# A change to a kernel

A Trainium2 kernel in Tile. Each change is traced through the code before it is run; then its result is given, and at the end why.

## The inputs

From the reference program:

~~~python
D_MODEL = 2048
BATCH = 1
SEQ = 256
DEPTH = 1
DEC_BATCH = 8
DEC_SEQ = 4
PAST_LEN = 2048
PAGE_SIZE = 128
MIX_WIDTH = D_MODEL
GLA_WIDTH = MIX_WIDTH // 2
HGRN_WIDTH = MIX_WIDTH - GLA_WIDTH
GLA_HEADS = 4
GLA_DK = GLA_WIDTH // 2 // GLA_HEADS
GLA_DV = GLA_WIDTH // GLA_HEADS
GLA_RANK = 16
GLA_TAU = 16.0
HGRN_EXPAND = 128
HGRN_HEADS = HGRN_WIDTH // HGRN_EXPAND
HGRN_DI = HGRN_WIDTH // HGRN_HEADS
D_FF = ((8 * D_MODEL // 3 + 255) // 256) * 256
CHUNK = 64
EPS = 1e-6
IN_SIZES = (GLA_HEADS * GLA_DK,
            GLA_HEADS * GLA_DK,
            GLA_WIDTH,
            GLA_RANK,
            GLA_WIDTH,
            HGRN_HEADS * HGRN_EXPAND,
            HGRN_HEADS * HGRN_EXPAND,
            HGRN_WIDTH,
            HGRN_WIDTH)
IN_WIDTH = sum(IN_SIZES)
kernel_name = "hymba_gla_hgrn2_macaron_step"
_drawn_inputs = setup_inputs
def setup_inputs(seed: int = 0) -> dict:
    key = jax.random.key(seed)
    ks = jax.random.split(key, 16)
    f32 = jnp.float32
    def nrm(k, shape, scale):
        return jax.random.normal(k, shape, f32) * scale
    return {
        "x_prompt": nrm(ks[0], (BATCH, SEQ, D_MODEL), 1.0),
        "x_sample": nrm(ks[1], (DEC_BATCH, DEC_SEQ, D_MODEL), 1.0),
        "state_gla": nrm(ks[2], (DEPTH, DEC_BATCH, GLA_HEADS, GLA_DK, GLA_DV), 1.0),
        "state_hgrn": nrm(ks[3], (DEPTH, DEC_BATCH, HGRN_HEADS, HGRN_EXPAND, HGRN_DI), 1.0),
        "norm_gains": 1.0 + nrm(ks[4], (DEPTH, 6, D_MODEL), 0.02),
        "ffn1_w_in": nrm(ks[5], (DEPTH, D_MODEL, 2 * D_FF), D_MODEL ** -0.5),
        "ffn1_w_out": nrm(ks[6], (DEPTH, D_FF, D_MODEL), D_FF ** -0.5),
        "ffn2_w_in": nrm(ks[7], (DEPTH, D_MODEL, 2 * D_FF), D_MODEL ** -0.5),
        "ffn2_w_out": nrm(ks[8], (DEPTH, D_FF, D_MODEL), D_FF ** -0.5),
        "mix_w_in": nrm(ks[9], (DEPTH, D_MODEL, IN_WIDTH), D_MODEL ** -0.5),
        "gla_w_gate_up": nrm(ks[10], (DEPTH, GLA_RANK, GLA_HEADS * GLA_DK), GLA_RANK ** -0.5),
        "gla_b_gate": nrm(ks[11], (DEPTH, GLA_HEADS * GLA_DK), 0.01),
        "gla_norm": 1.0 + nrm(ks[12], (DEPTH, GLA_DV), 0.02),
        "hgrn_gamma": nrm(ks[13], (DEPTH, HGRN_HEADS * HGRN_EXPAND), 0.1),
        "hgrn_norm": 1.0 + nrm(ks[14], (DEPTH, HGRN_DI), 0.02),
        "mix_w_out": nrm(ks[15], (DEPTH, MIX_WIDTH, D_MODEL), MIX_WIDTH ** -0.5),
    }
def setup_inputs(seed=0):
    import zlib
    import numpy as np
    out = dict(_drawn_inputs(seed))
    spreads = {}
    factors = {'gla_b_gate': 8.0, 'gla_norm': 5.893, 'hgrn_norm': 5.808}
    for name, (base, spread) in spreads.items():
        noise = np.random.default_rng([zlib.crc32(name.encode()), seed]).standard_normal(out[name].shape)
        drawn = base * np.exp(spread * noise) if base else spread * noise
        out[name] = __import__('jax').numpy.asarray(drawn.astype(out[name].dtype))
    for name, factor in factors.items():
        out[name] = (out[name] * factor).astype(out[name].dtype)
    return out
~~~

## The kernel

This version passes the check below. Parts that the changes do not touch are left out, as marked.

~~~python
import math
from contextlib import ExitStack
import concourse.bass as bass
import concourse.tile as tile
from concourse import mybir
from concourse.masks import make_identity
from concourse._compat import with_exitstack
F32 = mybir.dt.float32
F32R = mybir.dt.float32r
U8 = mybir.dt.uint8
AF = mybir.ActivationFunctionType
ALU = mybir.AluOpType
PSUM = bass.MemoryType.PSUM
P = 128
TP = 256
TS = 32
T = TP + TS
NB = 8
ST = 4
D = 2048
KT = D // P
DFF = 5632
CH = 512
NCH = DFF // CH
# ... lines 25 to 31 left out
class Weights:
    def __init__(self, tc, rawp, hlp):
# ... lines 34 to 37 left out
        self.behind = None
    def begin_extra(self, pool, units):
        self.extra, self.extra_units = pool, units
    def add(self, src):
        self.srcs.append(src)
# ... lines 43 to 66 left out
    def pieces(self, n):
        i = self.split
        raw = self.raws.pop(i)
# ... lines 70 to 83 left out
    def ahead(self, most=99):
        if self.behind is not None:
            ins, self.behind = self.behind, None
            with self.tc.issue_after(ins):
# ... lines 88 to 94 left out
    def next(self):
        if self.used >= self.split:
            self.ahead()
        p = self.parts.pop(self.used)
# ... lines 99 to 101 left out
def trunk_kernel(ctx, tc, x_prompt, x_sample, state_gla, state_hgrn, norm_gains, f1_in, f1_out, f2_in, f2_out,
                 mix_in, gla_up, gla_b, gla_norm, hgrn_gamma, hgrn_norm, mix_out, masks,
                 y_prompt, y_sample, sgp, shp, sgs, shs):
    nc = tc.nc
    V, S, G, PE = nc.vector, nc.scalar, nc.gpsimd, nc.tensor
    const = ctx.enter_context(tc.tile_pool(name="const", bufs=1))
    xpool = ctx.enter_context(tc.tile_pool(name="xpool", bufs=1))
    rawp = ctx.enter_context(tc.tile_pool(name="rawp", bufs=RAW_BUFS))
    hlp = ctx.enter_context(tc.tile_pool(name="hlp", bufs=HL_BUFS))
    mmp = ctx.enter_context(tc.tile_pool(name="mmp", bufs=5, space=PSUM))
    aux = ctx.enter_context(tc.tile_pool(name="aux", bufs=3, space=PSUM))
    sqp = ctx.enter_context(tc.tile_pool(name="sqp", bufs=2))
    colp = ctx.enter_context(tc.tile_pool(name="colp", bufs=2))
# ... lines 115 to 126 left out
    def act(out, in_, func, **kw):
        act_set(func)
        ins = S.activation(out, in_, func, **kw).ins
        order(ins, cur["load"])
        cur["users"].append(ins)
# ... lines 132 to 145 left out
    def ffn_ops():
        ops = [("in", 0, 1)]
        for c in range(1, NCH - 1):
            ops += [("in", c, 1), ("out", c - 1, 1)]
        return ops + [("in", NCH - 1, 1), ("out", NCH - 2, 2)]
    def ffn_units(w_in, w_out):
        for kind, c, n in ffn_ops():
            if kind == "in":
                block_units(w_in, c * CH, 0, KT)
                block_units(w_in, DFF + c * CH, 0, KT)
            else:
                for o in range(4):
                    block_units(w_out, o * 512, 4 * c, 4 * n)
    HORDER = [("hfq", 0), ("hi", 0), ("hfq", 1), ("hi", 1), ("hfq", 2), ("hfq", 3)]
    def wider(n):
        return {i for i in range(n - 44, n + 4) if i // 2 % 3 == (n + 2) // 2 % 3}
    ffn_units(f1_in[0], f1_out[0])
    mixer_start = len(W.srcs)
    mi = mix_in[0]
    for g in range(2):
        pair_units(mi, 256 * g, 512 + 256 * g, KT)
        block_units(mi, 1024 + 512 * g, 0, KT)
    for kind, g in HORDER:
        if kind == "hi":
            block_units(mi, 5136 + 512 * g, 0, KT)
        else:
            pair_units(mi, 4112 + 256 * g, 3088 + 256 * g, KT)
    for col in (2064, 2576, 6160, 6672):
        block_units(mi, col, 0, KT)
    for o in range(4):
        block_units(mix_out[0], o * 512, 0, KT)
    ffn2_start = len(W.srcs)
    ffn_units(f2_in[0], f2_out[0])
    ident = const.tile([P, P], F32, name="ident")
    make_identity(nc, ident)
    onesD = const.tile([P, P], F32, name="onesD")
    G.memset(onesD, 1.0 / D)
    epst = const.tile([P, 1], F32, name="epst")
    G.memset(epst, EPS)
    gate = const.tile([P, 3], F32, name="gate")
    prm = const.tile([P, 111], F32, name="prm")
    hg1 = const.tile([P, 2 * KT], F32, name="hg1")
# ... lines 188 to 193 stand in the diff
    x = [xpool.tile([P, T], F32, name=f"x{k}") for k in range(KT)]
    y = [xpool.tile([P, T], F32, name=f"y{k}") for k in range(KT)]
    xh = [xpool.tile([P, T], F32R, name=f"xh{k}") for k in range(KT)]
    xl = [xpool.tile([P, T], F32R, name=f"xl{k}") for k in range(KT)]
    rt = xpool.tile([P, T], F32, name="rt")
    rp = xpool.tile([P, T], F32, name="rp")
    acc = xpool.tile([P, T], F32, name="acc")
    def gain(i, k):
        return prm[:, i * KT + k:i * KT + k + 1]
    def split_to(parts, src, col):
        i1 = S.activation(parts[0], src, AF.Copy, scale=col).ins
        i2 = V.scalar_tensor_tensor(parts[1], src, col, parts[0].bitcast(F32), op0=ALU.mult, op1=ALU.subtract).ins
        return i1, i2
# ... lines 207 to 221 stand in the diff
        V.memset(xin[:, 2, :], 0.0)
        c = slice(j * TP, (j + 1) * TP)
        nc.sync.dma_start(xin[:, 0:2, :], x_prompt[0, :, c].rearrange("(t p) c -> p t c", p=P))
        nc.sync.dma_start(xin[0:TS, 2, :], x_sample[:, :, c].rearrange("b t c -> (b t) c"))
        xins.append(xin)
    load_x(0)
    W.load_row(0)
    W.load_row(1)
    load_x(1)
    W.load()
# ... lines 232 to 238 stand in the diff
            PE.matmul(ps[:, 0:P], onesD, onesD, start=True, stop=True)
    warm(7)
# ... lines 241 to 247 stand in the diff
            PE.transpose(tp[:, t * P:(t + 1) * P], xin[:, t, c], ident)
        PE.transpose(tp[:, TP:TP + P], xin[:, 2, c], ident)
        ins = split_to((xh[k], xl[k]), tp[:, 0:T], gain(0, k))
        with tc.issue_after(ins[0]), tc.issue_after(ins[1]):
            if k % 2:
# ... lines 253 to 258 stand in the diff
        with tc.issue_after(product[0]) if k >= FIRST else ExitStack():
            ins = x_tile(k)
        if k < 4:
            if k % 2 == 0:
                unit.append(W.pieces(2))
            with tc.issue_after(ins[0]), tc.issue_after(ins[1]):
                ins = next(unit[-1])
        if k % 2 == 1:
            if k >= 3:
# ... lines 268 to 275 stand in the diff
    warm(3)
    with tc.issue_after(ins[1]):
        V.tensor_scalar(hg1[:, 0:KT], prm[:, 16:32], 0.5, None, op0=ALU.mult)
        V.tensor_scalar(hg1[:, KT:], prm[:, 80:96], 0.5, None, op0=ALU.mult)
    def prm2():
        tp = auxtile("tp_prm2")
        PE.transpose(tp[:, 0:P], stage2, ident)
        V.tensor_copy(prm[:, 96:111], tp[:, 0:15])
    def lower_bounds():
        gam = prm[:, 100:108]
        V.tensor_tensor(lb, gam, gam, op=ALU.max)
        V.tensor_tensor(lb, gam, lb, op=ALU.subtract)
        act(lb, lb, AF.Exp)
        V.reciprocal(omlb, lb)
        V.tensor_tensor(omlb, lb, omlb, op=ALU.mult)
        V.tensor_tensor(lb, omlb, omlb, op=ALU.subtract)
        V.tensor_scalar(omlb, lb, -1.0, 1.0, op0=ALU.mult, op1=ALU.add)
    def sq_add(src, k, pool=0, late=KT, n=KT):
        sq = acc if k == 0 else sqp.tile([P, T], F32, name="sq", tag="sq")
        if k < late:
            ins = S.activation(sq, src, AF.Square).ins
        else:
            ins = V.tensor_tensor(sq, src, src, op=ALU.mult).ins
        if 0 < k < n:
            (G if k < pool else V).tensor_tensor(acc, acc, sq, op=ALU.add)
        return sq, ins
    def mean_cols(ms, parts, c0, c1, start):
        for i, part in enumerate(parts):
            for t, toks in enumerate(part):
                ins = PE.matmul(ms[:, c0 + t:c0 + t + 1], toks, onesD[:, 0:1], start=start and i + t == 0,
                                stop=i == len(parts) - 1, skip_group_check=True).ins
        rc = colp.tile([P, c1 - c0], F32, name="rc", tag="rc")
        act(rc, ms[:, c0:c1], AF.Sqrt, bias=epst)
        V.reciprocal(rc, rc)
        return rc, ins
    def spread(rc, name):
        ps = auxtile(name)
        for t in range(3):
            eye = ident if t < 2 else ident[:, P - TS:P]
            ins = PE.matmul(ps[:, t * P:min(t * P + P, T)], rc[:, t:t + 1].broadcast_to([P, P]), eye, start=t == 0,
                            stop=True, skip_group_check=True).ins
        return ps, ins
    def rstd(dst, part, name, tmps=None):
# ... lines 319 to 326 left out
        S.activation(t, r, AF.Square, scale=0.5 ** 0.5)
        S.activation(n, r, AF.Copy, scale=-1.0)
        V.scalar_tensor_tensor(t, ms[:, 0:T], EPS, t, op0=ALU.add, op1=ALU.mult)
        return V.scalar_tensor_tensor(dst, t, -1.5, n, op0=ALU.add, op1=ALU.mult).ins
    class PreNorm:
        def __init__(self, name, update, ahead, at):
            self.name, self.update, self.ahead, self.at, self.late = name, update, ahead, at, []
            self.tmps = None
        def tick0(self, k):
            for j in range(k + self.ahead, min(KT, k + self.ahead + 1)):
                self.split = self.update(j)
        def tick1(self, k):
            if k < 8:
                with tc.issue_after(self.split[0]), tc.issue_after(self.split[1]):
                    for j in (2 * k, 2 * k + 1):
                        sq_add(x[j], j)
            if k == self.at:
                ins = rstd(rt, acc, self.name, self.tmps and self.tmps())
                behind = [G.memset(gate[:, 0:1], 0.0).ins, V.tensor_copy(gate[:, 1:2], epst).ins,
                          S.activation(gate[:, 2:3], epst, AF.Copy).ins]
                self.behind = behind
                with ExitStack() as es:
                    for i in behind:
                        order(i, ins)
                        es.enter_context(tc.issue_after(i))
                    for f in self.late:
                        f()
    class Fill:
# ... lines 355 to 366 left out
        def products(self, mm, ps):
            self.ps = auxtile(self.name)
            n = 0
            for dst, parts in ((ps, self.tiles[0]), (self.ps[:, 0:T], self.tiles[1])):
                for k in range(EARLY):
                    for ready in mm(dst, k, parts[k], dst is not ps and k == EARLY - 1):
                        with ExitStack() as es:
                            if n >= self.some:
                                es.enter_context(tc.issue_after(self.mean if n < self.some + 5 else self.row))
# ... lines 376 to 379 left out
        def scaled(self):
            self.sum = sqp.tile([P, T], F32, name="fsum", tag="pn")
# ... lines 382 to 386 left out
    def post_norm(gcol, gnext, lasts, name, fill):
        parts = [[sq[:, c:c + P] for c in (0, P, T - P)] for sq in (acc, *(sq for sq, _ in lasts))]
        rc, fill.mean = mean_cols(auxtile(name), parts, 0, 3, True)
        if name != "postm":
            with tc.issue_after(lasts[-1][1]):
                W.ahead(1)
        def update(k):
            V.tensor_tensor(y[k], y[k], fill.scale[:, 0:T], op=ALU.mult)
            ins = V.scalar_tensor_tensor(x[k], y[k], gcol(k), x[k], op0=ALU.mult, op1=ALU.add).ins
            return *split_x(gnext, k), ins
        def go():
            fill.scale, fill.row = spread(rc, name + "s")
            for k in range(UPDATED):
                with ExitStack() as es:
                    if k == 1:
                        es.enter_context(tc.issue_after(ins[2]))
                    ins = update(k)
                if k == AHEAD:
                    W.behind = ins[0]
# ... lines 406 to 408 left out
    def block(name, nk, rhs, evac, width=512, tick=None, tail=1, hold=False, most=99, fill=None):
# ... lines 410 to 424 left out
        for u in range(nu - tail):
            w = ws.pop(0) if ws else W.next()
            for k in range(u * per, (u + 1) * per):
                if fill and k < UPDATED:
# ... lines 429 to 433 left out
                    with tc.issue_after(product[0]):
# ... lines 435 to 439 left out
                if tick is not None:
                    tick(k)
# ... lines 442 to 444 left out
        ws = [W.next() for _ in range(tail)]
        for f in range(nf):
            for k in range((nu - tail) * per, nk):
                mm(ws[k // per - (nu - tail)], f, k)
            evac(f, fill.total(ps[f][:, 0:T]) if fill and f == 0 else ps[f][:, 0:T])
        for k in range((nu - tail) * per, nk):
            if tick is not None:
                tick(k)
        if not hold:
            W.ahead()
    def xrhs(k):
        return xh[k], xl[k]
    def ffn(tag, gcol, gnext, pn, before, fill=None):
        final = gnext is None
        border = []
        with ExitStack() as pools:
            fp = pools.enter_context(tc.tile_pool(name=f"ffn{tag}", bufs=2))
            hid, final_tiles = {}, []
            def do_in(c):
                hh = fp.tile([P, 4, T], F32R, name=f"hh{tag}_{c}", tag="hh")
                hl = fp.tile([P, 4, T], F32R, name=f"hl{tag}_{c}", tag="hl")
                hid[c] = (hh, hl)
                gs = []
                def gate(g):
                    def run():
                        V.tensor_tensor(g, g, rt, op=ALU.mult)
                        act(g, g, AF.Silu)
                    return run
                def ev_gate(f, ps):
                    g = fp.tile([P, T], F32, name="g", tag="g", bufs=6)
                    gs.append(g)
                    if c == 0:
                        S.activation(g, ps, AF.Copy)
                        pn.late.append(gate(g))
                    else:
                        V.tensor_tensor(g, ps, rt, op=ALU.mult)
                        act(g, g, AF.Silu)
                def ev_up(f, ps):
                    u = fp.tile([P, T], F32, name="u", tag="u", bufs=3)
                    V.tensor_tensor(u, ps, rt, op=ALU.mult)
                    V.tensor_tensor(u, u, gs[f], op=ALU.mult)
                    S.activation(hh[:, f, :], u, AF.Copy)
                    V.tensor_tensor(hl[:, f, :], u, hh[:, f, :].bitcast(F32), op=ALU.subtract)
                if c == 0:
                    block(f"gate{tag}_0", KT, xrhs, ev_gate, tick=pn.tick0, most=1 if final else 0, fill=fill)
                    before.close()
                    if not final:
                        border.append(Border(mixer_start, hg1, gnext, 3))
                else:
                    block(f"gate{tag}_{c}", KT, xrhs, ev_gate)
# ... lines 495 to 501 stand in the diff
                    final_tiles.append((zp.tile([P, KT, 2, P], F32, name=f"{n}T"), zp.tile([P, D // 4], F32, name=f"{n}S")))
                final_tiles.append((zp.tile([P, 4, 8, TS], F32, name="b32"), zp.tile([P, 4, TS], F32, name="bs32")))
            def turn32(src, f):
                V.transpose(final_tiles[2][0][:, :, 2 * f:2 * f + 2, :],
                            src[:, 0:TP].rearrange("p (t q c) -> p q t c", t=2, q=4))
                V.transpose(final_tiles[2][1][:, f, :], src[:, TP:T])
            def move32(g, dst, dsts, queues):
                b32, bs32 = final_tiles[2]
                n = 0
                for b in range(4):
                    rows, cols = slice(b * TS, (b + 1) * TS), slice(b * TS, (b + 1) * TS)
                    for q in range(4):
                        queues[n % len(queues)].dma_start(
                            dst[q * TS:(q + 1) * TS, 4 * g:4 * g + 4, :, cols].rearrange("p k t c -> p (k t) c"),
                            b32[rows, q])
                        n += 1
                    queues[n % len(queues)].dma_start(
                        dsts[g * TS:(g + 1) * TS, :].rearrange("p (k c) -> p k c", c=P)[:, :, cols], bs32[rows])
            def by_token(src, k, dst, dsts):
                tp = auxtile("tp_f")
                for t in range(2):
                    PE.transpose(tp[:, t * P:(t + 1) * P], src[:, t * P:(t + 1) * P], ident)
                S.activation(dst[:, k], tp[:, 0:TP].rearrange("p (t c) -> p t c", c=P), AF.Copy)
            def samples(zss, dsts):
                tp = auxtile("tp_s")
                for f, z in enumerate(zss):
                    PE.transpose(tp[0:TS, f * P:(f + 1) * P], z[:, TP:T], ident)
                S.activation(dsts[3 * TS:P, :], tp[0:TS, :], AF.Copy)
            def do_out(c, n):
                hs = [hid.pop(c + i) for i in range(n)]
                if final:
                    zt, xt = final_tiles[0:2]
                end = c + n == NCH
                if end:
                    act_set(AF.Sqrt)
                    if not final:
                        border[0].fill.old()
                for o in range(4):
                    def ev(f, ps):
                        k = 4 * o + f
                        if c == 0:
                            S.activation(y[k], ps, AF.Copy)
                        else:
                            V.tensor_tensor(y[k], ps, y[k], op=ALU.add)
                        if end:
                            sq = sq_add(y[k], k, 0, KT - 2, KT - 1)
                            if k >= KT - 1:
                                lasts.append(sq)
                            if not final:
                                border[0].fill.new(k)
# ... lines 552 to 567 stand in the diff
                        if o == 3:
                            move32(c - 4, *xt, (G,))
            for kind, c, n in ffn_ops():
                do_out(c, n) if kind == "out" else do_in(c)
            if final:
                zt, xt = final_tiles[0:2]
                def rest():
                    by_token(zs[2], KT - 2, *zt)
                    by_token(zs[3], KT - 1, *zt)
                    samples(zs, zt[1])
                finish(lasts[0][0], rest, zt, xt)
                return None
        return post_norm(gcol, gnext, lasts, f"post{tag}", border[0].fill), border[0]
    def finish(last, rest, zt, xt):
        (zT, zS), (xT, xS) = zt, xt
        ms = auxtile("postf")
        rc, _ = mean_cols(ms, [[sq[:, t * P:(t + 1) * P] for t in range(2)] for sq in (acc, last)], 0, 2, True)
        four = []
        for sq in (acc, last):
            r = sqp.tile([P, 4, TS], F32, name="sq4", tag="pn")
            G.tensor_copy(r, sq[:, TP:T].unsqueeze(1).broadcast_to([P, 4, TS]))
            four.append([r.rearrange("p a b -> p (a b)")])
        rest()
        rcs, _ = mean_cols(ms, four, 2, 3, False)
        def add(o, z, x, t):
            V.scalar_tensor_tensor(o, z, rc[:, t:t + 1] if t < 2 else rcs, x, op0=ALU.mult, op1=ALU.add)
        for s in range(4):
            if s == 3:
                add(zS, zS, xS, 2)
                for q in range(4):
                    nc.sync.dma_start(y_sample[:, :, q * 512:(q + 1) * 512].rearrange("b t c -> (b t) c"),
                                      zS[q * TS:(q + 1) * TS, :])
            o = (hlp if s else rawp).tile([P, 2, 512], F32, name=f"o{s}", tag="wh" if s else "raw")
            for t in range(2):
                k = slice(4 * s, 4 * s + 4)
                add(o[:, t].rearrange("p (k c) -> p k c", c=P), zT[:, k, t], xT[:, k, t], t)
                nc.sync.dma_start(y_prompt[0, t * P:(t + 1) * P, s * 512:(s + 1) * 512], o[:, t])
    def mixer(pn, border):
        with ExitStack() as mx:
            gp = mx.enter_context(tc.tile_pool(name="gp", bufs=2))
            cst = mx.enter_context(tc.tile_pool(name="cst", bufs=1))
            tmp = mx.enter_context(tc.tile_pool(name="tmp", bufs=2))
            pn.tmps = lambda: [tmp.tile([P, T], F32, name=f"rs{t}", tag=t) for t in ("z", "lsg", "ls")]
            sp = []
            def scan_pool():
                border.pools.close()
                sp.append(mx.enter_context(tc.tile_pool(name="scan", bufs=2, side="right", reuse_waits="tile")))
                its.append(sp[0].tile([P, 256], F32, name="it", bufs=1))
                for i in range(2):
                    vs32.append(sp[0].tile([P, 512], F32, name=f"vs{i}", bufs=1))
                    qm.append(sp[0].tile([P, 9 * 64], F32R, name=f"qm{i}", bufs=1))
            ones = {dv: cst.tile([P, P], F32R, name=f"ones{dv}") for dv in (256, 128)}
            mk = cst.tile([P, 576], U8, name="mk")
            bmask = cst.tile([96, NB], F32, name="bmask")
            hgain = cst.tile([P, 3], F32, name="hgain")
            sel = cst.tile([P, TS], F32, name="sel")
            its, vs32, qm = [], [], []
            aw32, alr32 = y[KT - 2:], y[KT - 3]
            ahl = gp.tile([P, 1024], F32R, name="ahl", tag="V")
            aw = ahl[0:96, 512:1024]
            alr = cst.tile([96, T], F32R, name="alr")
            Dg = cst.tile([P, 2, 2, P], F32, name="Dg")
# ... lines 630 to 636 stand in the diff
                with tc.issue_after(pn.split[0]), tc.issue_after(pn.split[1]):
                    S.activation(av[:, :, 0:16], araw, AF.Copy)
                    V.tensor_tensor(av[:, :, 16:32], araw, av[:, :, 0:16].bitcast(F32), op=ALU.subtract)
            def setup():
                mi32 = sp[0].tile([P, 576], mybir.dt.int32, name="mi32", tag="Q", bufs=1)
                bm32 = tmp.tile([96, NB], mybir.dt.int32, name="bm32", tag="qs")
                G.dma_start(mi32, masks[:, 0:576])
                G.dma_start(bm32, masks[0:96, 576:584])
                for t in (*its, *vs32):
                    G.memset(t, 0.0)
                for g in range(2):
                    for i in range(6):
                        G.dma_start(aw32[g][16 * i:16 * i + 16, 0:256], gla_up[0][:, 256 * g:256 * g + 256])
                G.memset(Dg, 0.0)
                G.memset(Ds, 0.0)
                V.tensor_tensor(mi32[:, 0:64], mi32[:, 0:64],
                                mi32[:, 448:576].rearrange("p (n two) -> p n two", two=2)[:, :, 1], op=ALU.max)
                far = mi32[:, 384:448]
                some = tmp.tile([P, 1], mybir.dt.int32, name="some", tag="v3", bufs=4)
                V.tensor_reduce(some, mi32[:, 128:192], axis=mybir.AxisListType.X, op=ALU.max)
                G.tensor_tensor(far, mi32[:, 192:256], some.broadcast_to([P, 64]), op=ALU.mult)
                G.tensor_tensor(mi32[:, 192:256], mi32[:, 192:256], far, op=ALU.subtract)
                G.tensor_copy(mk, mi32)
                for a in range(2):
                    G.memset(qm[a].bitcast(F32), 0.0)
                V.tensor_tensor(sel, ident[:, 0:TS], ident[:, TS:2 * TS], op=ALU.add)
                G.tensor_copy(bmask, bm32)
                V.tensor_scalar(hgain, prm[:, 108:111], -0.5, None, op0=ALU.mult)
                for dv in (256, 128):
                    S.activation(ones[dv], onesD, AF.Copy, scale=float(D // dv))
            pn.late.append(setup)
            def halves(t, h, right):
                v = t[:, :, 0:T if h <= 2 else TP].rearrange("p a (n two k) -> p a n two k", two=2, k=h)
                return v[:, :, :, 1 if right else 0, :]
            def group_tiles(nm):
                return {n: gp.tile([P, 2, T], F32, name=f"{n}_{nm}", tag=n) for n in ("q", "k", "f")}
            def by_token(tp, src, src3):
                for t in range(2):
                    PE.transpose(tp[:, t * P:(t + 1) * P], src[:, t * P:(t + 1) * P], ident)
                PE.transpose(tp[0:96, TP:TP + P], src3, ident)
            def stack(dst, tp, low):
                S.activation(dst, tp[0:96, TP:TP + P], AF.Copy)
                r = slice(low, low + TS)
                V.tensor_tensor(dst[r, :], tp[r, TP:TP + P], dst[r, :].bitcast(F32), op=ALU.subtract)
            def vtiles(nm):
                vs32.append(vs32.pop(0))
                return (gp.tile([P, 2, 512], F32, name=f"V{nm}", tag="V"), vs32[-1],
                        gp.tile([96, 512], F32R, name=f"Vs{nm}", tag="Vs"))
            turns = []
            def ev_v(Vt, V32, Vs, y0=8):
                def ev(f, ps):
                    vt = y[y0 + f]
                    v3 = tmp.tile([P, 3, TS], F32, name="v3", tag="v3", bufs=4)
                    V.tensor_tensor(vt[:, 0:TP], ps[:, 0:TP], rt[:, 0:TP], op=ALU.mult)
                    V.tensor_tensor(v3, ps[:, TP:T].unsqueeze(1).broadcast_to([P, 3, TS]),
                                    rt[:, TP:T].unsqueeze(1).broadcast_to([P, 3, TS]), op=ALU.mult)
                    def turn():
# ... lines 694 to 696 left out
                        S.activation(Vt[:, 0:2, c], tp[:, 0:TP].rearrange("p (t c) -> p t c", c=P), AF.Copy)
                        S.activation(V32[0:TS, c], tp[0:TS, TP:TP + P], AF.Copy)
                        stack(Vs[:, c], tp, TS)
                    turns.append(turn)
# ... lines 701 to 707 left out
            def scan(d, Vt, V32, Vs, gla, ytile0, s0, sp_out, ss_out):
# ... lines 709 to 712 left out
                Q = sp[0].tile([P, 2, T], F32, name="Q", tag="Q", bufs=1)
                fs, c = [d["f"]], 0
                F = sp[0].tile([P, 2, 278], F32, name="F", tag="F", bufs=1)
                for n in (144, 72, 32, 16, 8, 4, 2):
                    fs.append(F[:, :, c:c + n])
# ... lines 718 to 721 left out
                def load_state():
                    if loads:
                        a, b0 = loads.pop(0)
                        t = sp[0].tile([P, nb, dv], F32, name="s0", tag="s0", bufs=5)
                        nc.sync.dma_start(t, s0[b0:b0 + nb, a].rearrange("b p v -> p b v"))
                        states[a, b0] = t
                R = sp[0].tile([P, 2, 2, T // 2], F32, name="R", tag="R", bufs=1)
# ... lines 729 to 735 left out
                def score01():
# ... lines 737 to 744 left out
                    for a in range(2):
                        c = T + a * TS
                        PE.matmul(po[0:TS, c:c + TS], k[:, a, TP:T], R[:, a, :, P:P + TS // 2],
# ... lines 748 to 771 left out
                def update(lv, keys=None):
                    h = 1 << lv
                    n = (T if h <= 2 else TP) // (2 * h)
                    f = fs[lv][:, :, 0:2 * n].rearrange("p a (n two) -> p a n two", two=2)
                    left, right = f[:, :, :, 0:1], f[:, :, :, 1:2]
# ... lines 777 to 779 left out
                    if keys is not False:
                        v = halves(k, h, False)
                        V.tensor_tensor(v, v, right.broadcast_to(v.shape), op=ALU.mult)
                    if h < P and not keys:
                        V.tensor_tensor(fs[lv + 1].unsqueeze(3), left, right, op=ALU.mult)
                def lay23(part):
                    if part == 0:
                        R2.append(sp[0].tile([P, 3, 2, TP // 2], F32, name="R2", tag="R", bufs=1))
# ... lines 788 to 791 left out
                    f = fs[2][:, :, 0:TP // 4].rearrange("p a (n four) -> p a n four", four=4)[:, :, :, 1:2]
# ... lines 793 to 810 left out
                def score(lv):
# ... lines 812 to 814 left out
                    if h == P:
                        for a in range(2):
                            PE.matmul(ps[:, a * P:(a + 1) * P], k[:, a, 0:P], Q[:, a, P:TP],
# ... lines 818 to 852 left out
                for step in range(LEVELS + 1):
# ... lines 854 to 860 left out
                    elif step == 1:
                        update(0)
                        lay(1, Q)
                    elif step == 2:
# ... lines 865 to 867 left out
                    elif step == 3:
                        put01(*pss.pop(1))
                        update(2, False)
                        lay23(1)
                    else:
# ... lines 873 to 875 left out
                        elif step == 5:
                            put23(*pss.pop(3))
                        else:
                            put(step - 2, pss.pop(step - 2))
                        update(step - 1)
                    if step == 3:
                        for a in range(2):
                            mh, ml = (qm[a][:, TS * i:TS * i + 544].rearrange("p (b c) -> p b c", c=68)[:, :, 0:ST]
                                      for i in range(2))
                            qa = Q[:, a, TP:T].rearrange("p (b t) -> p b t", t=ST)
                            S.activation(mh, qa, AF.Copy)
                            V.tensor_tensor(ml, qa, mh.bitcast(F32), op=ALU.subtract)
                            S.activation(K3[:, a], k[:, a, TP:T].unsqueeze(1).broadcast_to([P, 3, TS]), AF.Copy)
# ... lines 889 to 891 left out
                put(LEVELS - 1, pss.pop(LEVELS - 1))
# ... lines 893 to 897 left out
                def key_e(a, tp):
                    kd = sp[0].tile([P, 2, P], F32, name="kd", tag="kd")
                    ks = sp[0].tile([96, P], F32R, name="ks", tag="ks")
                    S.activation(kd, tp[:, 0:TP].rearrange("p (t c) -> p t c", c=P), AF.Copy)
# ... lines 902 to 909 left out
                def out(a):
                    vc = Vt[:, :, a * dv:(a + 1) * dv]
                    po, ss = auxtile("o"), auxtile("os")
                    for j in range(nv):
                        vj = vc[:, :, j * P:(j + 1) * P]
                        c0, c1, c2 = j * TP, j * TP + P, (j + 1) * TP
# ... lines 916 to 918 left out
                        c0 = TP + j * TS
# ... lines 920 to 922 left out
                def final(a):
# ... lines 924 to 927 left out
                    st = tmp.tile([P, dv], F32, name="st", tag="st", bufs=1)
                    S.activation(st, ps[:, 0:dv], AF.Copy)
                    G.dma_start(sp_out[a], st)
                def halve(a, b0):
                    load_state()
                    s = states[a, b0]
                    for i in range(2):
                        hl = sp[0].tile([P, 512], F32R, name="hl", tag="hl", bufs=4)
                        v = hl.rearrange("p (b two c) -> p b two c", two=2, c=dv)
                        sv = s[:, i * nb // 2:(i + 1) * nb // 2, :]
                        with tc.issue_after(pn.behind[1]), tc.issue_after(pn.behind[2]):
                            S.activation(v[:, :, 0, :], sv, AF.Copy)
                            V.tensor_tensor(v[:, :, 1, :], sv, v[:, :, 0, :].bitcast(F32), op=ALU.subtract)
                        hls.setdefault((a, b0), []).append(hl)
                def sample(a, b0):
                    s = states.pop((a, b0))
                    ks, bd = kds[a][1], bds.pop((a, b0))
# ... lines 945 to 951 left out
                    hl = hls.pop((a, b0))
                    for i in range(nb):
                        w = qm[a][:, (b0 + i) * 64:(b0 + i + 1) * 64]
                        for n in range(nv * i, nv * (i + 1)):
                            PE.matmul(pos[a][1][0:2 * TS, 0:TP], w, hl[n // 2][:, n % 2 * TP:(n % 2 + 1) * TP],
# ... lines 957 to 961 left out
                    G.dma_start(ss_out[b0:b0 + nb, a].rearrange("b p v -> p b v"), s)
# ... lines 963 to 968 left out
                def inter_b(a):
                    for j in range(nv):
                        c0 = TP + j * TS
                        PE.matmul(pos[a][1][:, c0:c0 + TS], its[0][:, j * P:(j + 1) * P], sel, start=False, stop=True,
                                  skip_group_check=True)
                def norm_a(a):
                    for j in range(nv):
                        yt = y[ytile0 + a * nv + j]
                        S.activation(yt[:, 0:TP], pos[a][0][:, j * TP:(j + 1) * TP], AF.Copy)
                        S.activation(yt[:, TP:T], pos[a][1][:, TP + j * TS:TP + (j + 1) * TS], AF.Copy)
# ... lines 979 to 983 left out
                    h = sqp.tile([P, T], F32R, name="nh", tag="pn")
                    l = sqp.tile([P, T], F32R, name="nl", tag="pn")
# ... lines 986 to 1011 left out
                for a in range(2):
# ... lines 1013 to 1031 left out
                    later.append([lambda: None, lambda: None, lambda a=a: norm_b(a), lambda a=a: norm_c(a)])
# ... lines 1033 to 1037 left out
            def tick(k=None):
                due = list(later)
                if turns and k != 0:
                    turns.pop(0)()
                step(k)
                for f in due:
                    f.pop(0)()
                    if not f:
                        later.remove(f)
            def step(k):
                if k is not None and gens and gens[0][2] and k < SCAN_LAG:
                    return
                while gens:
# ... lines 1051 to 1053 left out
                    except StopIteration:
                        gens.pop(0)
            def written(i):
                while gens and gens[0][0] <= i or later and i == 9:
                    tick()
            def ev_gla(d, first):
                def ev(f, ps):
                    dst = d["q"][:, f, :] if f < 2 else d["k"][:, f - 2, :]
                    scale = QSCALE if f < 2 else 1.0
                    if first:
                        S.activation(dst, ps, AF.Copy)
                        pn.late.append(lambda: V.scalar_tensor_tensor(dst, dst, scale, rt, op0=ALU.mult, op1=ALU.mult))
# ... lines 1066 to 1107 left out
            for g in range(2):
                d = group_tiles(f"g{g}")
                block(f"qk{g}", KT, xrhs, ev_gla(d, g == 0), tick=tick if g else pn.tick0, most=99 if g else 1,
# ... lines 1111 to 1113 left out
                if g == 0:
                    vt = vtiles("g0")
                    block("v0", KT, xrhs, ev_v(*vt),
                          tick=lambda k: (pn.tick1(k), split_lr() if k == 8 else a_lr() if k == 13 else None))
                    lower_bounds()
                    gla_decay(d, g)
                else:
                    gla_decay(d, g)
                    vt = vtiles("g1")
                    block("v1", KT, xrhs, ev_v(*vt), tick=tick)
                gens.append((g, scan(d, *vt, True, 4 * g, state_gla[0][:, 2 * g:2 * g + 2],
                                     sgp[0, 0, 2 * g:2 * g + 2], sgs[0][:, 2 * g:2 * g + 2]), True))
            ds, vts = {}, {}
            for kind, g in HORDER:
                if kind == "hi":
                    written(g)
                    vts[g] = vtiles(f"h{g}")
                    block(f"hi{g}", KT, xrhs, ev_v(*vts[g], 8 + 4 * g), tick=tick)
                else:
                    written(g)
                    ds[g] = group_tiles(f"h{g}")
                    block(f"hfq{g}", KT, xrhs, ev_hgrn(ds[g], g), tick=tick)
                for j in list(ds):
                    if j // 2 in vts:
                        c = slice((j % 2) * 256, (j % 2 + 1) * 256)
                        vt, v32, vs = vts[j // 2]
                        gens.append((2 + j, scan(ds.pop(j), vt[:, :, c], v32[:, c], vs[:, c], False, 8 + 2 * j,
# ... lines 1141 to 1151 left out
                        V.tensor_tensor(y[t], y[t], z, op=ALU.mult)
                    else:
                        s = z
                        act(z, z, AF.Silu)
                    V.tensor_tensor(y[t], y[t], s, op=ALU.mult)
                return ev
            def split_y(t):
                S.activation(xh[t], y[t], AF.Copy)
                V.tensor_tensor(xl[t], y[t], xh[t].bitcast(F32), op=ALU.subtract)
            def tick_silu(k):
                if k == 13:
                    written(9)
                    act_set(AF.Silu)
                else:
                    tick(k)
            def tick_last(k):
                if k < 12:
                    split_y(k)
            for n in range(4):
                block(f"gate{n}", KT, xrhs, ev_gate(n), tick=(tick, tick, tick_silu, tick_last)[n])
            for t in range(12, KT):
                split_y(t)
            act_set(AF.Sqrt)
        lasts = []
        border = Border(ffn2_start, prm[:, 3 * KT:], 4, 1)
        border.fill.old()
        for o in range(4):
            def ev(f, ps):
                k = 4 * o + f
                if k >= KT - 1:
                    lasts.append(sq_add(ps, k, 0, KT, KT - 1))
                ins = S.activation(y[k], ps, AF.Copy).ins
                if k < KT - 1:
                    _, i2 = sq_add(y[k], k, 0, KT - 2, KT - 1)
                if k == KT - 2:
                    with tc.issue_after(ins), tc.issue_after(i2):
                        W.ahead(1)
                border.fill.new(k)
            block(f"mo{o}", KT, xrhs, ev, tail=2 if o == 3 else 1, hold=o == 3)
        return post_norm(lambda k: gain(3, k), 4, lasts, "postm", border.fill), border
    class Border:
        def __init__(self, n, gains, gnext, some):
            self.pools = ExitStack()
# ... lines 1195 to 1201 stand in the diff
    ffn(2, lambda k: hg1[:, KT + k:KT + k + 1], None, PreNorm("pre3", u, UPDATED, 11), border.pools, border.fill)
_INS = ["x_prompt", "x_sample", "state_gla", "state_hgrn", "norm_gains", "ffn1_w_in", "ffn1_w_out", "ffn2_w_in",
        "ffn2_w_out", "mix_w_in", "gla_w_gate_up", "gla_b_gate", "gla_norm", "hgrn_gamma", "hgrn_norm", "mix_w_out"]
_OUTS = [(1, 256, 2048), (8, 4, 2048), (1, 1, 4, 128, 256), (1, 1, 8, 128, 128), (1, 8, 4, 128, 256),
         (1, 8, 8, 128, 128)]
def _masks():
    import numpy as np
    m = np.zeros((128, 584), np.int32)
    s = np.arange(128)[:, None]
    for lv in range(7):
        t = np.array([t for t in range(128) if (t >> lv) & 1])[None, :]
        m[:, lv * 64:(lv + 1) * 64] = (s >> lv) == (t >> lv) - 1
    m[:, 448:576] = np.eye(128)
    m[0:96, 576:] = (s[0:96] % 32 >> 2) == np.arange(8)[None, :]
    return m
def kernel(**inputs):
    import numpy as _np
    import concourse.bacc as _bacc
    import concourse.tile as _tile
    from concourse import mybir as _mybir
    from concourse.bass_utils import run_bass_kernel_spmd as _run
    nc = _bacc.Bacc("TRN2", target_bir_lowering=False, num_devices=1)
    arrays, args = {}, []
    for name in _INS + ["masks"]:
        a = _masks() if name == "masks" else _np.ascontiguousarray(inputs[name])
        arrays[f"in_{name}_dram"] = a
        args.append(nc.dram_tensor(f"in_{name}_dram", a.shape, _mybir.dt.from_np(a.dtype), kind="ExternalInput").ap())
    for i, shape in enumerate(_OUTS):
        args.append(nc.dram_tensor(f"out_{i}_dram", shape, _mybir.dt.float32, kind="ExternalOutput").ap())
    with _tile.TileContext(nc) as tc:
        trunk_kernel(tc, *args)
    r = _run(nc, [arrays], core_ids=[0])
    return tuple(r.results[0][f"out_{i}_dram"] for i in range(len(_OUTS)))
~~~

## The check

Each version is built for the chip and then run in the instruction-level simulator with its race detector on. The run must end, and the outputs must be finite and agree with the reference within bounds. A version can fail by a data race, a semaphore race, a deadlock, NaN or inf, wrong values, a read of memory that it has not written, or a refusal by the build. The simulator fills memory that was never written with NaN and refuses most reads of bytes that still belong to an earlier tile. Tile gives a tile its slot at its first write; tiles of one tag take their slots in the order in which the code first writes them, while other ready work may be reordered; a deadlock over slots is found when the kernel is built.

## Change 1, to the kernel above

~~~diff
--- before.py
+++ after.py
@@ -188,6 +188,7 @@
     lb = const.tile([P, 8], F32, name="lb")
     omlb = const.tile([P, 8], F32, name="omlb")
     FIRST = 2
+    TURNED = 8
     AHEAD = 4
     UPDATED = 8
     EARLY = 4
@@ -207,15 +208,11 @@
     def split_x(gi, k):
         return split_to((xh[k], xl[k]), x[k], gain(gi, k))
     first = ExitStack()
-    ldp = first.enter_context(tc.tile_pool(name="ld", bufs=8, side="right"))
+    ldp = first.enter_context(tc.tile_pool(name="ld", bufs=4, side="right"))
     stage = ldp.tile([96, P], F32, name="stage", bufs=1)
     stage2 = ldp.tile([P, P], F32, name="stage2", bufs=1)
     G.memset(stage2, 0.0)
     S.dma_start(stage, norm_gains.rearrange("o g (k p) -> (o g k) p", p=P))
-    G.dma_start(stage2[0:4, :], gla_b.rearrange("o (k p) -> (o k) p", p=P))
-    G.dma_start(stage2[4:12, :], hgrn_gamma.rearrange("o (k p) -> (o k) p", p=P))
-    G.dma_start(stage2[12:14, :], gla_norm.rearrange("o (k p) -> (o k) p", p=P))
-    G.dma_start(stage2[14:15, :], hgrn_norm)
     xins = []
     def load_x(j):
         xin = ldp.tile([P, 3, TP], F32, name=f"xin{j}", tag="xin")
@@ -232,7 +229,19 @@
     load_x(2)
     W.load()
     load_x(3)
-    load_x(4)
+    xb = ldp.tile([P, KT - TURNED, T // TS, TS], F32, name="xb", bufs=1)
+    for b in range(4):
+        G.dma_start(xb[b * TS:(b + 1) * TS, :, TP // TS, :],
+                    x_sample.rearrange("b t (k q c) -> (b t) k q c", q=4, c=TS)[:, TURNED:KT, b, :])
+    for k in range(TURNED, KT):
+        for b in range(4):
+            c = k * P + b * TS
+            G.dma_start(xb[b * TS:(b + 1) * TS, k - TURNED, 0:TP // TS, :],
+                        x_prompt[0, :, c:c + TS].rearrange("(n p) c -> p n c", p=TS))
+    G.dma_start(stage2[0:4, :], gla_b.rearrange("o (k p) -> (o k) p", p=P))
+    G.dma_start(stage2[4:12, :], hgrn_gamma.rearrange("o (k p) -> (o k) p", p=P))
+    G.dma_start(stage2[12:14, :], gla_norm.rearrange("o (k p) -> (o k) p", p=P))
+    G.dma_start(stage2[14:15, :], hgrn_norm)
     def warm(n):
         ps = auxtile("warm")
         for _ in range(n):
@@ -241,7 +250,15 @@
     tp = auxtile("tp_prm")
     PE.transpose(tp[:, 0:96], stage, ident[0:96, 0:96])
     V.tensor_copy(prm[:, 0:96], tp[:, 0:96])
+    def x_turn(k, ins):
+        if TURNED <= k < KT:
+            with tc.issue_after(ins[1]):
+                V.transpose(x[k], xb[:, k - TURNED].rearrange("p n c -> p (n c)"))
     def x_tile(k):
+        if k >= TURNED:
+            ins = split_x(0, k)
+            x_turn(k + 1, ins)
+            return ins
         xin, c = xins[k // 2], slice(k % 2 * P, (k % 2 + 1) * P)
         tp = auxtile(f"tp_x{k}")
         for t in range(2):
@@ -253,6 +270,7 @@
                 S.activation(x[k], tp[:, 0:T], AF.Copy)
             else:
                 V.tensor_copy(x[k], tp[:, 0:T])
+        x_turn(k + 1, ins)
         return ins
     unit = []
     def x_first(k):
@@ -268,8 +286,6 @@
                 with tc.issue_after(ins[0]), tc.issue_after(ins[1]):
                     W.ahead(1)
             W.fill()
-            if k // 2 + 5 < KT // 2:
-                load_x(k // 2 + 5)
         return ins
     for k in range(FIRST):
         ins = x_first(k)
@@ -495,7 +511,7 @@
                 if final and c == 0:
                     last_pool()
                 block(f"up{tag}_{c}", KT, xrhs, ev_up, tick=pn.tick1 if c == 0 else None)
-            lasts, zs = [], []
+            lasts, zs, waiting = [], [], []
             def last_pool():
                 zp = pools.enter_context(tc.tile_pool(name="last", bufs=1, side="right", reuse_waits="tile"))
                 for n in ("z", "x"):
@@ -552,16 +568,21 @@
                             else:
                                 z = fp.tile([P, T], F32, name="z", tag="z", bufs=4)
                                 S.activation(z, y[k], AF.Copy, scale=gcol(k))
-                                if o < 3:
+                                if o < 2:
                                     turn32(z, f)
                                     if f == 3:
                                         move32(o, *zt, (G, nc.sync))
+                                elif o == 2:
+                                    waiting.append(lambda: turn32(z, f))
+                                    if f == 3:
+                                        waiting.append(lambda o=o: move32(o, *zt, (G, nc.sync)))
                                 else:
                                     if f > 1:
                                         by_token(zs[f - 2], k - 2, *zt)
                                     zs.append(z)
                     block(f"out{tag}_{c}_{o}", 4 * n, lambda k: [t[:, k % 4, :] for t in hs[k // 4]], ev,
-                          tail=2 if end and o == 3 else 1, hold=end and o == 3)
+                          tail=2 if end and o == 3 else 1, hold=end and o == 3,
+                          tick=lambda k: waiting.pop(0)() if waiting and k else None)
                     k = 4 * (c - 4) + o
                     if final and 0 <= k < KT:
                         turn32(x[k], o)
@@ -630,7 +651,8 @@
             Ds = cst.tile([P, 2, TS], F32, name="Ds")
             Dflat = Dg.rearrange("p i a c -> p (i a) c")
             araw = tmp.tile([P, KT, 16], F32, name="araw", tag="ls")
-            S.dma_start(araw, mi[:, 2048:2064].rearrange("(k p) c -> p k c", p=P))
+            with tc.issue_after(pre1.behind[2]):
+                S.dma_start(araw, mi[:, 2048:2064].rearrange("(k p) c -> p k c", p=P))
             G.memset(ahl[:, 512:].bitcast(F32), 0.0)
             def split_lr():
                 av = ahl[:, 0:32 * KT].rearrange("p (k c) -> p k c", c=32)
@@ -1195,7 +1217,7 @@
             W.begin_extra(self.pools.enter_context(tc.tile_pool(name=f"hx{gnext}", bufs=2, side="right")), wider(n))
             self.fill = Fill(self.pools.enter_context(tc.tile_pool(name=f"fl{gnext}", bufs=1, side="right")),
                              f"fill{gnext}", gains, gnext, some)
-    pn = PreNorm("pre1", x_first, FIRST, 11)
+    pn = pre1 = PreNorm("pre1", x_first, FIRST, 11)
     pn.late.append(prm2)
     u, border = ffn(1, lambda k: hg1[:, k:k + 1], 2, pn, first)
     u, border = mixer(PreNorm("pre2", u, UPDATED, 10), border)
~~~

### Trace

1. The diff, hunk by hunk.
 - `TURNED = 8` is new.
 - Pool `ld` goes from 8 to 4 `xin` buffers. The four `stage2` DMAs move to after the x loads.
 - `load_x(4)` goes. `xb` [128, 8, 9, 32] arrives with 36 DMAs on the GpSimd queue.
 - `x_turn` transposes `xb` into `x[k]`. `x_tile` takes this path for k >= 8.
 - The rolling `load_x(k // 2 + 5)` in `x_first` goes.
 - List `waiting` defers `turn32`/`move32` of o == 2, and the out blocks gain a tick.
 - The `araw` DMA is put under `issue_after(pre1.behind[2])`, and `pn = pre1 = PreNorm(...)` names it.

2. Space in `ld`. `xin` is 3*256*4 = 3072 bytes per partition, so 8 were 24576. Four are 12288 and `xb` is 8*9*32*4 = 9216, together 21504. The pool shrinks.

3. Is any `xin` missing? `x_tile` reads `xins[k // 2]` only for k < 8, which is j = 0..3. `load_x(0)` to `load_x(3)` are all printed, so four tiles sit in four slots and no slot is reused. Closed.

4. Is `xb` completely written?
 - Prompt loop: k = 8..15, b = 0..3, destination `xb[b * TS:(b + 1) * TS, k - TURNED, 0:TP // TS, :]`, which is [32, 8, 32]. The source `"(n p) c -> p n c"` with p = 32 over 256 tokens is also [32, 8, 32].
 - Sample loop: the destination at middle index 8 is [32, 8, 32]. The source `[:, TURNED:KT, b, :]` of [32, 16, 4, 32] is [32, 8, 32].
 - All 128 partitions, 8 k and 9 blocks are covered. Dim 0 is the partition on the SBUF side and later dims stay in the row. No byte is left as NaN.

5. Are the transposed values right? `xb[32b+p, k-8, n, c]` = prompt[32n+p, 128k+32b+c]. The Trainium skill's VectorE page says the transpose works on independent 32x32 blocks, not the full 128x128. Block (b, n) then gives `x[k][32b+c, 32n+p]` = prompt token 32n+p, feature 128k+32b+c.
 - Check k = 8, b = 1, n = 2, p = 3, c = 5: row 37, column 67 receives token 67, feature 1061 = 8*128+37. Correct.
 - For n = 8, columns 256..287 hold sample token p in `(b t)` order, matching the old `xin[0:TS, 2, :]`. Feature index k*128+q*32+c with q = b also matches.
 - Operands are both fp32 in SBUF, 288 = 9*32 columns. `turn32` already transposes `src[:, TP:T]` into a same-shaped [128, 32], so the shape convention holds.

6. Is `x[k]` written before `split_x(0, k)` reads it? `x_tile(7)` ends in `x_turn(8, ins)`. `x_tile(8)` splits x[8], then turns 9. The last trip, `x_tile(15)`, calls `x_turn(16)`, which is false. Each writer is traced one call before its reader, and Tile inserts the waits, also between the GpSimd DMAs and the transpose. `issue_after(ins[1])` places transpose k+1 behind the VectorE split of k; split k+1 follows it, so no cycle.

7. Does the consumer get `xh[k]` in time? `tick0(k)` runs `x_first(k + 2)`, so by k = 13 tile 15 is traced, before the product of k = 14. `ins` remains a pair, as `self.split[0]` and `[1]` require. With k >= 8 the surrounding `issue_after(product[0])` finds no TensorE instruction, which only removes pacing.

8. The pool's closing: `before.close()` follows the gate block, after every `x_turn` is traced. `stage2` is read in `prm2` later than that, but a release depends on all accessors. Its DMAs still come after `G.memset(stage2, 0.0)` and before `prm2` in trace order, so the rows hold the parameters.

9. GpSimd descriptors: one prompt DMA has 32*8 = 256 runs of 128 bytes. `move32` sends the same-sized pieces (32 rows, 8 groups of 32) on G, so no single DMA is larger than those.

10. Do the lambdas bind late? `lambda: turn32(z, f)` captures `z` and `f` of one call of `ev`, each call having its own cells. `o`, which the loop would change, is bound by `o=o`. `zt` is fixed in `do_out`. The four entries are thus distinct, with `move32(2, ...)` fifth.

11. Is `waiting` drained? At the end c = 9, n = 2, nk = 8. In block o == 2 the ticks after evac may pop some. In block o == 3 the ticks k = 1..7 give seven pops for at most five entries, whether before or after evac. For other blocks the list is empty. `finish` is called after, so zT is traced as written before its `add`.

12. Can the `z` slots lock? Tag `z` has 4 buffers; o == 2 fills them and o == 3 needs them again. With `tail=2`, some ticks come after evac, so the write of z for o == 3 may be traced before a `turn32` that frees its slot. That `turn32` needs only z of o == 2 and `b32` and `bs32`, freed by the o == 1 DMAs, already traced. It is a VectorE instruction with no edge to the new z. Order within tag `z` stays, and the transpose, ready, may go ahead. The ScalarE writes wait for it, then `by_token` follows. No cycle. The unit size is left out, but neither size changes this.

13. Could `b32` be overwritten early? The o == 2 turns come after `move32(1)` and before `move32(2)` in trace order, and the o == 3 tiles go by `by_token`. The x moves end at c = 7. Closed by the tracked order.

14. `pre1`: `mixer` is called after `ffn(1, ...)`, where `tick1` at k = 11 sets `self.behind = behind`; index 2 is the ScalarE Copy. `araw` is issued on the ScalarE queue, and the edge points to an earlier instruction. `araw` remains the first `ls` tile. Not a lock.

15. Forecast: nothing found fails. The riskiest access is the o == 3 reuse of `z`, closed by `turn32` being independent of the new z; the transposed layout is closed by the index check of step 5. The version is expected to pass.

Verdict before the run: it passes the check (chance of passing: 86 in 100).

### Result

The version passed the check. It also gave the right result on a Trainium2 chip.

## Why change 1 passed

A near version read memory that it had not written, or went out of bounds:

~~~text
RuntimeError: Attempt to read data for sbuf tensor zT_16795 (id: 1981) accessed memory that's potentially conflicting with
  - fill4xl0_15370 (line 375, id: 1823)
  - fill4xh1_15371 (line 375, id: 1824)
  - fill4xl1_15372 (line 375, id: 1825)
  - fill4xh2_15373
~~~

From that version to this one:

~~~diff
--- before.py
+++ after.py
@@ -576,5 +576,5 @@
                                     waiting.append(lambda: turn32(z, f))
                                     if f == 3:
-                                        waiting.append(lambda: move32(o, *zt, (G, nc.sync)))
+                                        waiting.append(lambda o=o: move32(o, *zt, (G, nc.sync)))
                                 else:
                                     if f > 1:
~~~

The place most easily broken is the deferred `waiting.append(lambda o=o: move32(o, *zt, (G, nc.sync)))`. It is queued by the evacuation of f == 3 in the o == 2 block, behind four `turn32` entries. With two equal units, the tail ticks k = 4..7 pop those four. With four or eight units, entries remain too. So `move32` runs in the o == 3 block, where the loop's `o` is already 3. The default `o=o` keeps 2, and the move fills `dst[..., 4 * g:4 * g + 4, ...]`, groups 8..11 of zT.

The near version differs only in that default. Its late read gives g = 3, so the move goes to groups 12..15 and to rows 96..127 of zS. Nothing then writes groups 8..11 of zT. In `finish`, s == 2 reads `zT[:, k, t]` with k = 8..11. The message names zT and bytes conflicting with older fill tiles, which fits this read; that it is exactly s == 2 is likely. The deciding rule is Python's late binding in the code, together with the check's refusal of bytes of an earlier tile. `z` and `f` need no default, since each call of `ev` has its own.

The trace in hindsight. Step 10 decided it, with the popping count of step 11. Step 12 is false where it says the o == 3 write "may be traced before a `turn32` that frees its slot". For equal units of 4, 2 or 1 key tiles, the o == 2 tail pops 4, 2 or 1 entries, and the o == 3 ticks before evac supply 0, 3 or 5 more. All four turns are thus traced first; its conclusion of no lock stands. Step 12 rests partly on the left-out unit size; the seven pops of step 11 do not depend on it. Step 8 leans on the release rule for a `stage2` read after `before.close()`. The pass settles these for the simulator, and the chip's right result supports the layout of step 5.

To carry over. When work is deferred through closures queued inside a loop, check for each captured name whether the loop rebinds it before the closure runs, and whether every slice of the destination still gets its writer.
